# A change to a kernel

A Trainium2 kernel in Tile. Each change is traced through the code before it is run; then its result is given, and at the end why.

## The inputs

From the reference program:

~~~python
D_MODEL = 1024
BATCH = 1
SEQ = 1024
DEPTH = 1
EXPAND = 2
D_INNER = EXPAND * D_MODEL
D_CONV = D_INNER // 2
D_RET = D_INNER - D_CONV
RET_HEADS = 4
RET_QK_DIM = 256
RET_V_DIM = D_RET // RET_HEADS
CONV_WIDTH = 31
CHUNK = 128
ROPE_BASE = 10000.0
NORM_EPS = 1e-6
N_IN = 3 * D_CONV + 2 * RET_HEADS * RET_QK_DIM + 2 * D_RET
kernel_name = "hybrid_conformer_conv_retention_adaln"
_first_inputs = setup_inputs
_narrow_inputs = setup_inputs
_drawn_inputs = setup_inputs
def setup_inputs(seed: int = 0) -> dict:
    key = jax.random.key(seed)
    ks = jax.random.split(key, 16)
    f32 = jnp.float32
    nrm = lambda k, shape, s: jax.random.normal(k, shape, f32) * s
    return {
        "x": nrm(ks[0], (BATCH, SEQ, D_MODEL), 1.0),
        "c": nrm(ks[1], (BATCH, D_MODEL), 1.0),
        "ada_w": nrm(ks[2], (DEPTH, D_MODEL, 3 * D_MODEL), 0.5 * D_MODEL ** -0.5),
        "ada_b": nrm(ks[3], (DEPTH, 3 * D_MODEL), 0.02),
        "norm_g": 1.0 + nrm(ks[4], (DEPTH, D_MODEL), 0.02),
        "w_in": nrm(ks[5], (DEPTH, D_MODEL, N_IN), D_MODEL ** -0.5),
        "conv_w": nrm(ks[6], (DEPTH, CONV_WIDTH, D_CONV), CONV_WIDTH ** -0.5),
        "conv_b": nrm(ks[7], (DEPTH, D_CONV), 0.02),
        "conv_ln_g": 1.0 + nrm(ks[8], (DEPTH, D_CONV), 0.02),
        "conv_ln_b": nrm(ks[9], (DEPTH, D_CONV), 0.02),
        "conv_pw": nrm(ks[10], (DEPTH, D_CONV, D_CONV), D_CONV ** -0.5),
        "ret_gn_g": 1.0 + nrm(ks[11], (DEPTH, D_RET), 0.02),
        "ret_gn_b": nrm(ks[12], (DEPTH, D_RET), 0.02),
        "w_out": nrm(ks[13], (DEPTH, D_INNER, D_MODEL), D_INNER ** -0.5),
        "final_g": 1.0 + nrm(ks[14], (D_MODEL,), 0.02),
    }
def setup_inputs(seed=0):
    import zlib
    import numpy as np
    out = dict(_first_inputs(seed))
    spreads = {}
    factors = {'ada_b': 3.791,
     'norm_g': 8.0,
     'conv_b': 27.429,
     'conv_ln_g': 41.248,
     'conv_ln_b': 39.522,
     'ret_gn_g': 27.845,
     'ret_gn_b': 27.975,
     'final_g': 8.34}
    for name, (base, spread) in spreads.items():
        noise = np.random.default_rng([zlib.crc32(name.encode()), seed]).standard_normal(out[name].shape)
        drawn = base * np.exp(spread * noise) if base else spread * noise
        out[name] = __import__('jax').numpy.asarray(drawn.astype(out[name].dtype))
    for name, factor in factors.items():
        out[name] = (out[name] * factor).astype(out[name].dtype)
    return out
def setup_inputs(seed=0):
    out = dict(_narrow_inputs(seed))
    wider = {'conv_ln_g': 4.64, 'conv_ln_b': 4.65, 'ret_gn_g': 4.6, 'ret_gn_b': 4.6, 'final_g': 3.26}
    for name, times in wider.items():
        mean = out[name].mean()
        out[name] = (mean + times * (out[name] - mean)).astype(out[name].dtype)
    return out
def setup_inputs(seed=0):
    import zlib
    import numpy as np
    out = dict(_drawn_inputs(seed))
    spreads = {}
    factors = {}
    for name, (base, spread) in spreads.items():
        noise = np.random.default_rng([zlib.crc32(name.encode()), seed]).standard_normal(out[name].shape)
        drawn = base * np.exp(spread * noise) if base else spread * noise
        out[name] = __import__('jax').numpy.asarray(drawn.astype(out[name].dtype))
    for name, factor in factors.items():
        out[name] = (out[name] * factor).astype(out[name].dtype)
    return out
~~~

## The kernel

This version passes the check below.

~~~python
from contextlib import ExitStack
import concourse.bass as bass
import concourse.tile as tile
from concourse import mybir
from concourse._compat import with_exitstack
F32 = mybir.dt.float32
F32R = mybir.dt.float32r
AF = mybir.ActivationFunctionType
ALU = mybir.AluOpType
P = 128
S = 1024
D = 1024
H = 4
KT = D // P
TT = S // P
CW = 31
PAD = CW - 1
EPS = 1e-6
TAPS_LATER = 3000
LOADS_EARLIER = 800
PAD_SW = 24
PAD_W = 88
CH = 256
NCH = S // CH
HALF = 512
EARLY = (8, 0, 9, 1)
HK = KT // 2
STD = (22, 23)
PAIRS = ([("b", 10, 11), ("a", 2, 3), ("q", 24, 25), ("b", 12, 13), ("a", 4, 5), ("k", 32, 33), ("b", 14, 15),
          ("a", 6, 7), ("q", 26, 27), ("r", 40, 41), ("k", 34, 35), ("r", 42, 43), ("q", 28, 29), ("g", 16, 17),
          ("k", 36, 37), ("r", 44, 45), ("q", 30, 31), ("r", 46, 47), ("k", 38, 39), ("g", 18, 19), ("g", 20, 21)])
V_C, V_SH, V_SC, V_NG, V_CB, V_LG, V_LB, V_GG, V_GB, V_CW = 0, 8, 16, 24, 32, 40, 48, 56, 64, 72
V_N = V_CW + KT * CW
K_G, K_G2, K_KD = 0, 2 * H, 4 * H
K_N = 6 * H
CHUNK_DECAY = [float((1.0 - 2.0 ** (-5.0 - h)) ** CH) for h in range(H)]
@with_exitstack
def hybrid_layer(ctx: ExitStack, tc: tile.TileContext, x, vec, c_row, ada_ss, ada_g, adab_g, w_e, w_s, w_p, w_v,
                 w_pw, w_out, final_g, cs, masks, kc, ident, out):
    nc = tc.nc
    SUB, ADD, MUL = ALU.subtract, ALU.add, ALU.mult
    const = ctx.enter_context(tc.tile_pool(name="const", bufs=1))
    big = ctx.enter_context(tc.tile_pool(name="big", bufs=1))
    dram = ctx.enter_context(tc.tile_pool(name="dram", bufs=1, space=bass.MemoryType.DRAM))
    mmp = ctx.enter_context(tc.tile_pool(name="mm", bufs=4, space=bass.MemoryType.PSUM))
    d_y = dram.tile([KT, P, S], F32, name="d_y")
    d_cg = dram.tile([KT, P, S], F32, name="d_cg")
    d_yr = dram.tile([KT, P, S], F32, name="d_yr")
    d_yc = dram.tile([KT, P, S], F32, name="d_yc")
    d_a = dram.tile([KT, P, S], F32, name="d_a")
    d_sg = dram.tile([KT, P, S], F32, name="d_sg")
    d_b12 = dram.tile([HK, P, HALF], F32, name="d_b12")
    d_qk = dram.tile([2, H, P, 2, S], F32, name="d_qk")
    d_v = dram.tile([2, P, TT, HALF], F32, name="d_v")
    def split(hi, lo, src, eng=None):
        nc.scalar.copy(hi, src)
        (eng or nc.vector).tensor_tensor(lo, src, hi.bitcast(F32), op=SUB)
    def load_w(src, shape, name, pool, eng=None):
        raw = pool.tile(shape, F32, tag="raw", name=f"raw_{name}", bufs=2)
        nc.sync.dma_start(raw, src)
        hi = pool.tile(shape, F32R, tag="hi", name=f"hi_{name}")
        lo = pool.tile(shape, F32R, tag="lo", name=f"lo_{name}")
        split(hi, lo, raw, eng)
        return hi, lo
    def mm3(ps, lh, ll, rh, rl, start, stop, more=False):
        nc.tensor.matmul(ps, lh, rh, start=start, stop=False, skip_group_check=more)
        nc.tensor.matmul(ps, lh, rl, start=False, stop=False, skip_group_check=more)
        nc.tensor.matmul(ps, ll, rh, start=False, stop=stop, skip_group_check=more)
    def unit(wh, wl, rh, rl, name, halves_first=False, pool=None, tag="mm"):
        ps = [(pool or mmp).tile([P, HALF], F32, tag=tag, name=f"ps_{name}_{i}") for i in range(2)]
        order = [(k, i) for k in range(KT) for i in range(2)]
        if halves_first:
            order.sort(key=lambda o: o[1])
        for k, i in order:
            sl = slice(i * HALF, (i + 1) * HALF)
            mm3(ps[i], wh[:, k], wl[:, k], rh[k][:, sl], rl[k][:, sl], k == 0, k == KT - 1)
        return ps
    vec_t = const.tile([P, V_N], F32, name="vec_t")
    ident_t = const.tile([P, P], F32, name="ident_t")
    kc_t = const.tile([P, K_N], F32, name="kc_t")
    ones_t = const.tile([P, P], F32, name="ones_t")
    nc.vector.memset(ones_t, 1.0)
    mhalf = const.tile([P, 8], F32, name="mhalf")
    nc.vector.memset(mhalf, -0.5)
    cact = const.tile([P, KT], F32, name="cact")
    shift = const.tile([P, KT], F32, name="shift")
    gsc = const.tile([P, KT], F32, name="gsc")
    ysum = const.tile([P, S], F32, name="ysum")
    def col(base, k):
        return vec_t[:, base + k:base + k + 1]
    def bcast_rsqrt(pool, psp, sums, scale, n, rb):
        v = pool.tile([P, n], F32, tag="rs_v", name="rs_v")
        nc.vector.tensor_scalar(v, sums, scale, EPS, op0=MUL, op1=ADD)
        r = pool.tile([P, n], F32, tag="rs_r", name="rs_r")
        nc.gpsimd.tensor_tensor(r, v, mhalf[:, :n], op=ALU.pow)
        for j in range(n):
            dg = pool.tile([P, P], F32, tag="rs_d", name="rs_d", bufs=4)
            nc.vector.tensor_scalar(dg, ident_t, r[:, j:j + 1], None, op0=MUL)
            nc.tensor.matmul(rb[:, j * P:(j + 1) * P], ones_t, dg, start=True, stop=True)
    xts = [big.tile([P, D], F32, tag="big", name=f"xt{t}", bufs=17) for t in range(TT)]
    uh = [big.tile([P, S], F32R, tag="big", name=f"uh{k}", bufs=17) for k in range(KT)]
    ul = [big.tile([P, S], F32R, tag="big", name=f"ul{k}", bufs=17) for k in range(KT)]
    conv_ctx = ctx.enter_context(ExitStack())
    convp = conv_ctx.enter_context(tc.tile_pool(name="conv", bufs=2, side="right"))
    S1, S2 = slice(0, HALF), slice(HALF, S)
    head_ctx = ctx.enter_context(ExitStack())
    whp = head_ctx.enter_context(tc.tile_pool(name="wh", bufs=2))
    hp = head_ctx.enter_context(tc.tile_pool(name="head", bufs=1))
    xs_ctx = ctx.enter_context(ExitStack())
    xs_p = xs_ctx.enter_context(tc.tile_pool(name="xs", bufs=1, side="right"))
    xs_p.tile([P, PAD_SW], F32, name="pads")
    xs = xs_p.tile([P, KT, S], F32, name="xs")
    sw = xs_ctx.enter_context(tc.tile_pool(name="sw", bufs=2, side="right"))
    hps = head_ctx.enter_context(tc.tile_pool(name="headps", bufs=1, space=bass.MemoryType.PSUM))
    def head():
        cbc = hp.tile([P, D], F32, name="cbc")
        junk2 = hp.tile([P, D], mybir.dt.bfloat16, name="junk2")
        junk = hp.tile([P, D], mybir.dt.bfloat16, name="junk")
        scg = hp.tile([P, KT], F32, name="scg")
        def halves(i):
            return slice(i * HALF, (i + 1) * HALF)
        def load_mod(k):
            aw = hp.tile([P, 2, D], F32, tag="aw", name=f"aw{k}", bufs=3)
            nc.sync.dma_start(aw, ada_ss[k])
            return aw
        def load_we(k):
            raw = whp.tile([P, 4 * P], F32, tag="raw", name=f"wer{k}")
            nc.sync.dma_start(raw, w_e[k])
            hi = whp.tile([P, 4 * P], F32R, tag="hi", name=f"weh{k}")
            lo = whp.tile([P, 4 * P], F32R, tag="lo", name=f"wel{k}")
            nc.scalar.copy(hi, raw)
            nc.vector.tensor_tensor(lo, raw, hi.bitcast(F32), op=SUB)
            return hi, lo
        def load_x(t):
            nc.sync.dma_start(xts[t], x[t])
        def norm(t, xt_):
            ms = hp.tile([P, 1], F32, tag="ms", name=f"ms{t}", bufs=3)
            nc.scalar.activation(junk2, xt_, AF.Square, scale=D ** -0.5, accum_out=ms)
            nc.gpsimd.tensor_scalar(ms, ms, EPS, None, op0=ADD)
            nc.gpsimd.tensor_tensor(ms, ms, mhalf[:, 0:1], op=ALU.pow)
            nc.vector.tensor_scalar(xt_, xt_, ms, None, op0=MUL)
            for q in range(2):
                tp = hps.tile([P, 4, P], F32, tag=("paa", "pbb", "pcc", "pdd")[(2 * t + q) % 4], name=f"xp{t}{q}")
                for j in range(4):
                    k = 4 * q + j
                    nc.tensor.transpose(tp[:, j], xt_[:, k * P:(k + 1) * P], ident_t)
                dst = xs[:, 4 * q:4 * q + 4, t * P:(t + 1) * P]
                if q == 0 and t < 7:
                    nc.scalar.copy(dst, tp)
                else:
                    nc.vector.tensor_copy(dst, tp)
        def mod(k, aw):
            m = mg = hp.tile([P, 2], F32, tag="mod", name=f"mod{k}", bufs=2)
            for j in ((1,) if k == 0 else (0, 1)):
                nc.vector.scalar_tensor_tensor(junk, aw[:, j], 1.0, cbc, op0=MUL, op1=MUL, accum_out=m[:, j:j + 1])
            if k == 0:
                m = mmp.tile([P, 2], F32, tag="mm", name="mod0p")
                for c in range(KT):
                    nc.tensor.matmul(m[:, 0:1], aw[:, 0, c * P:(c + 1) * P], cact[:, c:c + 1],
                                     start=c == 0, stop=c == KT - 1)
            nc.scalar.activation(shift[:, k:k + 1], m[:, 0:1], AF.Identity, bias=col(V_SH, k))
            nc.scalar.activation(gsc[:, k:k + 1], mg[:, 1:2], AF.Identity, scale=col(V_NG, k), bias=scg[:, k:k + 1])
        def make_u(k, sl):
            g, b = gsc[:, k:k + 1], shift[:, k:k + 1]
            nc.scalar.activation(uh[k][:, sl], xs[:, k, sl], AF.Identity, scale=g, bias=b)
            nc.scalar.activation(xs[:, k, sl], xs[:, k, sl], AF.Identity, scale=g, bias=b)
            nc.vector.tensor_tensor(ul[k][:, sl], xs[:, k, sl], uh[k][:, sl].bitcast(F32), op=SUB)
        crow = const.tile([1, D], F32, tag="sig", name="crow")
        nc.sync.dma_start(crow, c_row)
        nc.scalar.activation(crow, crow, AF.Silu)
        nc.sync.dma_start(ident_t, ident)
        for t in range(TT):
            load_x(t)
            if t == 1:
                nc.sync.dma_start(vec_t, vec)
                nc.scalar.activation(cact, vec_t[:, V_C:V_C + KT], AF.Silu)
        aw = load_mod(0)
        we = load_we(0)
        for i in range(2):
            cp = hps.tile([P, HALF], F32, tag=("pcc", "pdd")[i], name=f"cp{i}")
            nc.tensor.matmul(cp, ones_t[0:1, :], crow[:, halves(i)], start=True, stop=True)
            nc.vector.tensor_copy(cbc[:, halves(i)], cp)
        nc.vector.tensor_scalar(scg, vec_t[:, V_SC:V_SC + KT], 1.0, None, op0=ADD)
        nc.vector.tensor_tensor(scg, scg, vec_t[:, V_NG:V_NG + KT], op=MUL)
        for t in range(4):
            norm(t, xts[t])
        mod(0, aw)
        make_u(0, halves(0))
        for t in range(4, TT):
            norm(t, xts[t])
        make_u(0, halves(1))
        ps = [[mmp.tile([P, HALF], F32, tag="mm", name=f"ps_e{n}{i}") for i in range(2)] for n in range(2)]
        ps += [[hps.tile([P, HALF], F32, tag=t, name=f"ps_{t}") for t in u] for u in (("pcc", "pbb"), ("paa", "pdd"))]
        def step(k, we, n, i):
            mm3(ps[n][i], we[0][:, n * P:(n + 1) * P], we[1][:, n * P:(n + 1) * P], uh[k][:, halves(i)],
                ul[k][:, halves(i)], k == 0, k == KT - 1)
        for i in range(2):
            for n in range(4):
                step(0, we, n, i)
        for k in range(1, KT):
            aw = load_mod(k)
            we = load_we(k)
            mod(k, aw)
            make_u(k, slice(0, S))
            for n in range(4):
                for i in range(2):
                    step(k, we, n, i)
        raw = hp.tile([P, len(STD), D], F32, tag="aw", name="raw_s", bufs=3)
        nc.sync.dma_start(raw, w_s)
        ws = []
        for j, n in enumerate(STD):
            hi = sw.tile([P, KT, P], F32R, tag="hi", name=f"hi_s{n}")
            lo = sw.tile([P, KT, P], F32R, tag="lo", name=f"lo_s{n}")
            split(hi, lo, raw[:, j].rearrange("p (k c) -> p k c", k=KT))
            ws.append((hi, lo))
        return ps, ws
    def conv_taps(m, ap=None, yp=None):
        with tc.high_priority(offset=-TAPS_LATER):
            if ap is None:
                ap = convp.tile([P, PAD + S], F32, tag="a", name=f"a{m}")
                nc.gpsimd.memset(ap[:, :PAD], 0.0)
                nc.sync.dma_start(ap[:, PAD:], d_a[m])
            y = convp.tile([P, S], F32, tag="y", name=f"y{m}", bufs=1)
            acc = y if yp is None else yp.tile([P, S], F32, tag="y", name=f"yp{m}")
            nc.scalar.activation(acc, ap[:, 0:S], AF.Identity, scale=col(V_CW, m * CW), bias=col(V_CB, m))
            for j in range(1, CW):
                nc.vector.scalar_tensor_tensor(acc, ap[:, j:j + S], col(V_CW, m * CW + j), acc, op0=MUL, op1=ADD)
            if yp is not None:
                nc.scalar.copy(y, acc)
            (nc.gpsimd if yp is None else nc.sync).dma_start(d_y[m], y)
            if m == 0:
                nc.gpsimd.tensor_copy(ysum, y)
            else:
                nc.gpsimd.tensor_tensor(ysum, ysum, y, op=ADD)
    def conv_early(m, ps):
        sg = const.tile([P, S], F32, tag="sig", name=f"sig{m}")
        for i in range(2):
            nc.scalar.activation(sg[:, i * HALF:(i + 1) * HALF], ps[0][i], AF.Sigmoid)
        ap = convp.tile([P, PAD + S], F32, tag="a", name=f"a{m}")
        nc.gpsimd.memset(ap[:, :PAD], 0.0)
        for i in range(2):
            sl = slice(i * HALF, (i + 1) * HALF)
            nc.vector.tensor_tensor(ap[:, PAD + i * HALF:PAD + (i + 1) * HALF], ps[1][i], sg[:, sl], op=MUL)
        return ap
    def values_ps(t, ws, name):
        ps = mmp.tile([P, HALF], F32, tag="mm", name=f"ps_{name}{t}")
        sl = slice(t * P, (t + 1) * P)
        for k in range(KT):
            mm3(ps, uh[k][:, sl], ul[k][:, sl], *ws[k], k == 0, k == KT - 1)
        return ps
    def values_out(g, t, vs, eng):
        eng.dma_start(d_v[g, :, t:t + vs.shape[1]], vs)
    early, w_std = head()
    nc.sync.dma_start(kc_t, kc)
    a_early = [conv_early(0, early[:2]), conv_early(1, early[2:])]
    head_ctx.close()
    one_ctx = ctx.enter_context(ExitStack())
    early_p = one_ctx.enter_context(tc.tile_pool(name="early", bufs=1, reuse_waits="tile"))
    pools = {"a": early_p}
    for tag, dt, bufs in (("rawa", F32, 3), ("rawb", F32, 3), ("sum", F32, 3), ("pha", F32R, 2), ("pla", F32R, 2)):
        early_p.tile([P, HK, P], dt, tag=tag, name=f"first_{tag}", bufs=bufs)
    tpool = one_ctx.enter_context(tc.tile_pool(name="t", bufs=1, reuse_waits="tile"))
    th = {i: tpool.tile([P, HK, HALF], F32R, name=f"th{i}") for i in (2, 3, 4)}
    tl = {i: tpool.tile([P, HK, HALF], F32R, name=f"tl{i}") for i in (2, 3, 4)}
    for k in range(HK):
        x11, x12, x21, x22 = xs[:, k, S1], xs[:, k, S2], xs[:, k + HK, S1], xs[:, k + HK, S2]
        nc.sync.dma_start(d_b12[k], x12)
        nc.vector.tensor_tensor(x11, x12, x11, op=SUB)
        nc.vector.tensor_tensor(x12, x22, x12, op=SUB)
        nc.vector.tensor_tensor(x22, x22, x11, op=SUB)
        nc.vector.tensor_tensor(x21, x21, x22, op=SUB)
        split(th[2][:, k], tl[2][:, k], x22)
        split(th[3][:, k], tl[3][:, k], x12)
        split(th[4][:, k], tl[4][:, k], x21)
    def parts(pools, src, p, n):
        tag, bufs = ("a", 2) if n in ("11", "12") else ("b", 5)
        hi = pools[tag].tile([P, HK, P], F32R, tag="ph" + tag, name=f"ph{p}_{n}", bufs=bufs)
        lo = pools[tag].tile([P, HK, P], F32R, tag="pl" + tag, name=f"pl{p}_{n}", bufs=bufs)
        nc.scalar.copy(hi, src)
        nc.gpsimd.tensor_tensor(lo, src, hi.bitcast(F32), op=SUB)
        return hi, lo
    def blocks(p, pools):
        raw = {}
        for i, b in enumerate(("11", "12", "21", "22")):
            raw[b] = early_p.tile([P, HK, P], F32, tag="rawa" if i < 2 else "rawb", name=f"pr{p}_{b}", bufs=3)
            nc.sync.dma_start(raw[b], w_p[p, i])
        def sum_(n, a, b, op, out=None):
            out = early_p.tile([P, HK, P], F32, tag="sum", name=f"sm{p}_{n}", bufs=3) if out is None else out
            nc.gpsimd.tensor_tensor(out, a, b, op=op)
            return out
        o = {"11": parts(pools, raw["11"], p, "11"), "12": parts(pools, raw["12"], p, "12")}
        s3 = sum_("s3", raw["11"], raw["21"], SUB)
        s1 = sum_("s1", raw["21"], raw["22"], ADD, raw["21"])
        s2 = sum_("s2", s1, raw["11"], SUB)
        yield o, {"s2": s2, "s1": s1, "s3": s3, "22": raw["22"]}
        s4 = sum_("s4", raw["12"], s2, SUB)
        yield s4
    first_blocks = blocks(0, pools)
    first_parts = next(first_blocks)
    def gate_out(n, ps):
        cg = const.tile([P, S], F32, tag="sig", name=f"cg{n}")
        for i in range(2):
            nc.scalar.activation(cg[:, i * HALF:(i + 1) * HALF], ps[i], AF.Silu)
        nc.scalar.dma_start(d_cg[n - 16], cg)
    for j, n in enumerate(STD):
        ps = unit(*w_std[j], uh, ul, f"s{n}")
        if j == 0:
            gate_out(n, ps)
    for k in range(HK):
        split(uh[k][:, S2], ul[k][:, S2], xs[:, k, S1])
    xs_ctx.close()
    with tc.tile_pool(name="one", bufs=1, reuse_waits="tile") as op_, \
            tc.tile_pool(name="oneps", bufs=1, space=bass.MemoryType.PSUM) as ops:
        pools["b"] = op_
        def operands(p):
            g = first_blocks if p == 0 else blocks(p, pools)
            o, rest = first_parts if p == 0 else next(g)
            if p == 0:
                gate_out(n, ps)
            for b in ("s2", "s1", "s3"):
                o[b] = parts(pools, rest[b], p, b)
            o["s4"] = parts(pools, next(g), p, "s4")
            o["22"] = parts(pools, rest["22"], p, "22")
            return o
        for m in range(2):
            conv_taps(m, a_early[m], ops)
        def quarter(j):
            def of(k):
                if j == "11":
                    return uh[k][:, S1], ul[k][:, S1]
                if j == "21":
                    return uh[k + HK][:, S1], ul[k + HK][:, S1]
                if j == "22":
                    return uh[k + HK][:, S2], ul[k + HK][:, S2]
                if j == "t1":
                    return uh[k][:, S2], ul[k][:, S2]
                i = int(j[1])
                return th[i][:, k], tl[i][:, k]
            return of
        def product(ps, op, j, start, stop):
            mv = quarter(j)
            for k in range(HK):
                rh, rl = mv(k)
                mm3(ps, op[0][:, k], op[1][:, k], rh, rl, start and k == 0, k == HK - 1, not start or not stop)
        sigs = {}
        cs_t = op_.tile([P, 2, S], F32, name="cs_t")
        turned = {}
        def rotary(which, m, i, src, n):
            sl = slice(i * HALF, (i + 1) * HALF)
            cos, sin = cs_t[:, 0, sl], cs_t[:, 1, sl]
            key = (m // 2, i)
            if key not in turned:
                dst = op_.tile([P, 2, HALF], F32, tag="ro", name=f"ro{n}", bufs=2)
                t = op_.tile([P, HALF], F32, tag="sn", name=f"rt{n}", bufs=5)
                nc.vector.tensor_tensor(dst[:, m % 2], src, cos, op=MUL)
                nc.vector.tensor_tensor(t, src, sin, op=MUL)
                turned[key] = dst, t
                return
            dst, t = turned.pop(key)
            if m % 2:
                nc.vector.tensor_tensor(dst[:, 1], src, cos, op=MUL)
                nc.vector.tensor_tensor(src, src, sin, op=MUL)
                nc.vector.tensor_tensor(dst[:, 0], dst[:, 0], src, op=SUB)
                nc.vector.tensor_tensor(dst[:, 1], dst[:, 1], t, op=ADD)
            else:
                nc.vector.tensor_tensor(dst[:, 0], src, cos, op=MUL)
                nc.vector.tensor_tensor(src, src, sin, op=MUL)
                nc.vector.tensor_tensor(dst[:, 1], dst[:, 1], src, op=ADD)
                nc.vector.tensor_tensor(dst[:, 0], dst[:, 0], t, op=SUB)
            nc.sync.dma_start(d_qk["qk".index(which), (m - 24) // 2 % H][:, :, sl], dst)
        def consume(kind, m, i, src, n):
            sl = slice(i * HALF, (i + 1) * HALF)
            if kind in "qk":
                rotary(kind, m, i, src, n)
                return
            if kind == "a":
                sg = sigs.pop((m, i))
                nc.vector.tensor_tensor(sg, src, sg, op=MUL)
                nc.sync.dma_start(d_a[m][:, sl], sg)
                return
            dst = op_.tile([P, HALF], F32, tag="sg" if kind == "b" else "sn", name=f"o{n}", bufs=4 if kind == "b" else 5)
            nc.scalar.activation(dst, src, AF.Sigmoid if kind == "b" else AF.Silu)
            if kind == "b":
                sigs[m - 8, i] = dst
            else:
                nc.sync.dma_start((d_sg[m - 40] if kind == "r" else d_cg[m - 16])[:, sl], dst)
        def snap(ps, n):
            sn = op_.tile([P, HALF], F32, tag="sn", name=f"sn{n}", bufs=5)
            nc.scalar.copy(sn, ps)
            return sn
        def pair(p, kind, m1, m2):
            o = operands(p)
            a = mmp.tile([P, HALF], F32, tag="mm", name=f"pa{p}")
            product(a, o["11"], "11", True, False)
            c1 = snap(a, f"{p}c")
            d = mmp.tile([P, HALF], F32, tag="mm", name=f"pd{p}")
            product(d, o["12"], "21", True, True)
            nc.vector.tensor_tensor(d, d, c1, op=ADD)
            consume(kind, m1, 0, d, f"{p}11")
            yield
            product(a, o["s2"], "t2", False, False)
            u2 = snap(a, f"{p}u2")
            b = ops.tile([P, HALF], F32, tag="b", name=f"pb{p}", bufs=2)
            product(b, o["s1"], "t1", True, False)
            c5 = snap(b, f"{p}c5")
            product(a, o["s3"], "t3", False, False)
            nc.vector.tensor_tensor(c5, a, c5, op=ADD)
            consume(kind, m2, 1, c5, f"{p}22")
            yield
            product(a, o["22"], "t4", False, True)
            consume(kind, m2, 0, a, f"{p}21")
            product(b, o["s4"], "22", False, True)
            nc.vector.tensor_tensor(b, b, u2, op=ADD)
            consume(kind, m1, 1, b, f"{p}12")
            yield
        last = None
        for p in range(len(PAIRS) + 1):
            now = pair(p, *PAIRS[p]) if p < len(PAIRS) else None
            if now is not None:
                next(now)
            if p == 0:
                nc.sync.dma_start(cs_t, cs)
            if last is not None:
                next(last)
                kind, *ms = PAIRS[p - 1]
                for m in ms if kind == "a" else ():
                    conv_taps(m, None, ops if m < KT - 1 else None)
            if now is not None:
                next(now)
            last = now
        for k in range(HK):
            x12 = op_.tile([P, HALF], F32, tag="sn", name=f"x12_{k}", bufs=5)
            nc.sync.dma_start(x12, d_b12[k])
            split(uh[k][:, S2], ul[k][:, S2], x12)
        ws = []
        for k in range(KT):
            raw = early_p.tile([P, HALF], F32, tag="raw" + "ab"[k % 2], name=f"wv0{k}", bufs=3)
            nc.sync.dma_start(raw, w_v[0, k // 2][:, k % 2])
            hi, lo = (t[:, k % HK] for t in ((th[2], tl[2]), (th[3], th[4]))[k // HK])
            split(hi, lo, raw, nc.gpsimd)
            ws.append((hi, lo))
        for t in range(0, TT, 2):
            vs = op_.tile([P, 2, HALF], F32, tag="ro", name=f"vs0{t}", bufs=2)
            for i in range(2):
                ps = values_ps(t + i, ws, "v0")
                if t + 2 < TT:
                    nc.scalar.copy(vs[:, i], ps)
                else:
                    nc.vector.tensor_copy(vs[:, i], ps)
            values_out(0, t, vs, nc.gpsimd)
    one_ctx.close()
    conv_ctx.close()
    pad_p = ctx.enter_context(tc.tile_pool(name="pad", bufs=1, side="right"))
    pad_p.tile([P, PAD_W], F32, name="padw")
    wpool = ctx.enter_context(tc.tile_pool(name="w", bufs=4, side="right", reuse_waits="tile"))
    fo = ctx.enter_context(tc.tile_pool(name="fo", bufs=1, side="right", reuse_waits="tile"))
    with tc.tile_pool(name="ret", bufs=1, reuse_waits="tile") as rp, \
            tc.tile_pool(name="retps", bufs=1, space=bass.MemoryType.PSUM) as rps:
        for tag, n, dt, bufs in (("mask", 3 * P, F32, 1), ("q", HALF, F32, 2), ("k", HALF, F32, 2), ("v", HALF, F32, 2),
                                 ("sg", HALF, F32, 2), ("vch", HALF, F32R, 2), ("vcl", HALF, F32R, 2),
                                 ("vs", HALF, F32, 3), ("state", HALF, F32, 1), ("sth", HALF, F32R, 2),
                                 ("stl", HALF, F32R, 2), ("ob", HALF, F32, 2), ("rn", CH, F32, 2), ("yn", CH, F32, 2),
                                 ("sh", 3 * P, F32R, 2), ("sl", 3 * P, F32R, 2), ("sm", 3 * P, F32, 1),
                                 ("gap", P, F32, 1), ("ktl", HALF, F32R, 2)):
            rp.tile([P, n], dt, tag=tag, name=f"first_{tag}", bufs=bufs)
        def ln_squares():
            negmu = const.tile([P, S], F32, tag="sig", name="negmu")
            for i in range(2):
                sl = slice(i * HALF, (i + 1) * HALF)
                mu = mmp.tile([P, HALF], F32, tag="mm", name=f"mu{i}")
                nc.tensor.matmul(mu, ones_t, ysum[:, sl], start=True, stop=True)
                nc.scalar.mul(negmu[:, sl], mu, -1.0 / D)
            for m in range(KT):
                yt = fo.tile([P, S], F32, tag="yt", name=f"ys{m}", bufs=2)
                nc.sync.dma_start(yt, d_y[m])
                nc.vector.tensor_tensor(yt, yt, negmu, op=ADD)
                nc.sync.dma_start(d_y[m], yt)
                if m == 0:
                    nc.scalar.activation(ysum, yt, AF.Square)
                else:
                    sq = fo.tile([P, S], F32, tag="xh", name=f"sq{m}", bufs=2)
                    nc.scalar.activation(sq, yt, AF.Square)
                    nc.vector.tensor_tensor(ysum, ysum, sq, op=ADD)
        def ln_scale():
            var = mmp.tile([P, TT], F32, tag="mm", name="var")
            for t in range(TT):
                nc.tensor.matmul(var[:, t:t + 1], ysum[:, t * P:(t + 1) * P], ones_t[:, 0:1], start=True, stop=True)
            rstd = const.tile([P, TT], F32, name="rstd")
            nc.vector.tensor_scalar(rstd, var, 1.0 / D, EPS, op0=MUL, op1=ADD)
            nc.gpsimd.tensor_tensor(rstd, rstd, mhalf, op=ALU.pow)
            rbs = const.tile([P, S], F32, tag="sig", name="rbs")
            for i in range(2):
                rb = mmp.tile([P, HALF], F32, tag="mm", name=f"rb{i}")
                for j in range(4):
                    dg = fo.tile([P, P], F32, tag="rs_d", name=f"rs_d{i}{j}", bufs=4)
                    nc.vector.tensor_scalar(dg, ident_t, rstd[:, 4 * i + j:4 * i + j + 1], None, op0=MUL)
                    nc.tensor.matmul(rb[:, j * P:(j + 1) * P], ones_t, dg, start=True, stop=True)
                nc.scalar.copy(rbs[:, i * HALF:(i + 1) * HALF], rb)
            return rbs
        w_v1 = []
        def values(ts):
            if not w_v1:
                for j in range(4):
                    hi, lo = load_w(w_v[1, j], [P, 2, HALF], f"v1{j}", wpool)
                    w_v1.extend((hi[:, i], lo[:, i]) for i in range(2))
            for t in ts:
                vs = rp.tile([P, 1, HALF], F32, tag="vs", name=f"vs{t}", bufs=3)
                nc.scalar.copy(vs[:, 0], values_ps(t, w_v1, "v1"))
                values_out(1, t, vs, nc.scalar)
        def retention(h):
            state = st_h = st_l = None
            mask_t = rp.tile([P, 3 * P], F32, tag="mask", name=f"mask{h}")
            with tc.high_priority(offset=LOADS_EARLIER):
                nc.sync.dma_start(mask_t, masks[:, h])
            for c in range(NCH):
                ts = slice(c * CH, (c + 1) * CH)
                n = f"{h}{c}"
                def chunk(tag, src):
                    hi = rp.tile([P, 2, CH], F32R, tag=tag + "h", name=f"{tag}h{n}", bufs=2)
                    lo = rp.tile([P, 2, CH], F32R, tag=tag + "l", name=f"{tag}l{n}", bufs=2)
                    split(hi, lo, src)
                    return hi, lo
                def load_c(tag, src):
                    t = rp.tile([P, 2, CH], F32, tag=tag, name=f"{tag}{n}", bufs=2)
                    with tc.high_priority(offset=LOADS_EARLIER):
                        nc.sync.dma_start(t, src)
                    return t
                q, k = (load_c("qk"[i], d_qk[i, h][:, :, ts]) for i in range(2))
                sg = load_c("sg", d_sg[2 * h:2 * h + 2, :, ts].rearrange("d p s -> p d s"))
                vh, vl = chunk("vc", load_c("v", d_v[h // 2, :, 2 * c:2 * c + 2, h % 2 * 2 * P:(h % 2 + 1) * 2 * P]))
                if c < NCH - 1:
                    kth = rp.tile([P, 2, 2 * P], F32R, tag="kth", name=f"kth{n}", bufs=2)
                    ktl = rp.tile([P, 2, 2 * P], F32R, tag="ktl", name=f"ktl{n}", bufs=2)
                    kps = rps.tile([P, 2, 2 * P], F32, tag="up", name=f"kp{n}")
                    for j in range(2):
                        kp = kps[:, j]
                        for d in range(2):
                            nc.tensor.transpose(kp[:, d * P:(d + 1) * P],
                                                k[:, d, j * P:(j + 1) * P], ident_t)
                        kd = kc_t[:, K_KD + 2 * h + j:K_KD + 2 * h + j + 1]
                        nc.scalar.activation(kth[:, j], kp, AF.Copy, scale=kd)
                        nc.vector.scalar_tensor_tensor(ktl[:, j], kp, kd, kth[:, j].bitcast(F32), op0=MUL, op1=SUB)
                kh, kl = chunk("kc", k)
                qh, ql = chunk("qc", q)
                sp = rps.tile([P, 3 * P], F32, tag="sp", name=f"sp{n}")
                for d in range(2):
                    mm3(sp[:, 0:CH], kh[:, d, 0:P], kl[:, d, 0:P], qh[:, d], ql[:, d], d == 0, d == 1)
                for d in range(2):
                    mm3(sp[:, CH:CH + P], kh[:, d, P:CH], kl[:, d, P:CH], qh[:, d, P:CH], ql[:, d, P:CH],
                        d == 0, d == 1)
                sm = rp.tile([P, 3 * P], F32, tag="sm", name=f"sm{n}")
                nc.vector.tensor_tensor(sm, sp, mask_t, op=MUL)
                sh = rp.tile([P, 3 * P], F32R, tag="sh", name=f"sh{n}", bufs=2)
                sl_ = rp.tile([P, 3 * P], F32R, tag="sl", name=f"sl{n}", bufs=2)
                split(sh, sl_, sm)
                op = rps.tile([P, 2, 2 * P], F32, tag="op", name=f"op{n}")
                mm3(op[:, 0], sh[:, 0:P], sl_[:, 0:P], vh[:, 0], vl[:, 0], True, False)
                mm3(op[:, 1], sh[:, P:CH], sl_[:, P:CH], vh[:, 0], vl[:, 0], False, False)
                mm3(op[:, 1], sh[:, CH:CH + P], sl_[:, CH:CH + P], vh[:, 1], vl[:, 1], False, c == 0)
                if c > 0:
                    for i in range(2):
                        for d in range(2):
                            mm3(op[:, i], qh[:, d, i * P:(i + 1) * P], ql[:, d, i * P:(i + 1) * P],
                                st_h[:, d], st_l[:, d], False, i == 1 and d == 1)
                if c < NCH - 1:
                    up = rps.tile([P, 2, 2 * P], F32, tag="up", name=f"up{n}")
                    for d in range(2):
                        for j in range(2):
                            mm3(up[:, d], kth[:, j, d * P:(d + 1) * P], ktl[:, j, d * P:(d + 1) * P],
                                vh[:, j], vl[:, j], j == 0, j == 1)
                    if c == 0:
                        state = rp.tile([P, 2, 2 * P], F32, tag="state", name=f"state{h}")
                        nc.vector.tensor_copy(state, up)
                    else:
                        nc.vector.scalar_tensor_tensor(state, state, CHUNK_DECAY[h], up, op0=MUL, op1=ADD)
                    st_h = rp.tile([P, 2, 2 * P], F32R, tag="sth", name=f"sth{n}", bufs=2)
                    st_l = rp.tile([P, 2, 2 * P], F32R, tag="stl", name=f"stl{n}", bufs=2)
                    split(st_h, st_l, state)
                ob = rp.tile([P, 2, 2 * P], F32, tag="ob", name=f"ob{n}", bufs=2)
                nc.scalar.copy(ob, op)
                st6 = rp.tile([P, 2, 6], F32, tag="st6", name=f"st6{n}", bufs=2)
                mv = rp.tile([P, 2, 2], F32, tag="mv", name=f"mv{n}", bufs=2)
                for i in range(2):
                    nc.vector.bn_stats(st6[:, i], ob[:, i])
                    nc.vector.bn_aggr(mv[:, i], st6[:, i])
                rs = rp.tile([P, 2], F32, tag="rs", name=f"rs{n}", bufs=2)
                nb = rp.tile([P, 2], F32, tag="nb", name=f"nb{n}", bufs=2)
                nc.gpsimd.tensor_tensor(rs, mv[:, :, 1], kc_t[:, K_G2 + 2 * h:K_G2 + 2 * h + 2], op=MUL)
                nc.gpsimd.tensor_scalar(rs, rs, EPS, None, op0=ADD)
                nc.gpsimd.tensor_tensor(rs, rs, mhalf[:, :2], op=ALU.pow)
                nc.gpsimd.tensor_tensor(rs, rs, kc_t[:, K_G + 2 * h:K_G + 2 * h + 2], op=MUL)
                nc.vector.scalar_tensor_tensor(nb, mv[:, :, 0], -1.0, rs, op0=MUL, op1=MUL)
                tp = rps.tile([P, 2, CH], F32, tag="tr", name=f"tp{n}")
                for i in range(2):
                    rn = rp.tile([P, 2 * P], F32, tag="rn", name=f"rn{n}{i}", bufs=2)
                    nc.scalar.activation(rn, ob[:, i], AF.Identity, scale=rs[:, i:i + 1], bias=nb[:, i:i + 1])
                    for d in range(2):
                        nc.tensor.transpose(tp[:, d, i * P:(i + 1) * P], rn[:, d * P:(d + 1) * P], ident_t)
                for d in range(2):
                    yn = rp.tile([P, CH], F32, tag="yn", name=f"yn{n}{d}", bufs=2)
                    nc.scalar.activation(yn, tp[:, d], AF.Identity, scale=col(V_GG, 2 * h + d),
                                         bias=col(V_GB, 2 * h + d))
                    nc.vector.tensor_tensor(sg[:, d], sg[:, d], yn, op=MUL)
                (nc.gpsimd if h == H - 1 else nc.sync).dma_start(d_yr[2 * h:2 * h + 2, :, ts].rearrange("d p s -> p d s"), sg)
        def norm_z(m):
            yt = fo.tile([P, S], F32, tag="yt", name=f"yt{m}", bufs=2)
            nc.sync.dma_start(yt, d_y[m])
            nc.vector.tensor_tensor(yt, yt, rbs, op=MUL)
            nc.scalar.activation(yt, yt, AF.Silu, scale=col(V_LG, m), bias=col(V_LB, m))
            hi = big.tile([P, S], F32R, tag="big", name=f"zh{m}", bufs=17)
            lo = big.tile([P, S], F32R, tag="big", name=f"zl{m}", bufs=17)
            split(hi, lo, yt)
            return hi, lo
        zh, zl = [None] * KT, [None] * KT
        for h in range(H):
            retention(h)
            if h == 0:
                ln_squares()
            if h < 2:
                values(range(h * HK, (h + 1) * HK))
            if h == 1:
                rbs = ln_scale()
                for m in range(KT):
                    zh[m], zl[m] = norm_z(m)
    def pointwise(m):
        ps = unit(*load_w(w_pw[m], [P, KT, P], f"pw{m}", wpool), zh, zl, f"pw{m}")
        cg = fo.tile([P, S], F32, tag="xh", name=f"cgl{m}", bufs=2)
        nc.sync.dma_start(cg, d_cg[m])
        for i in range(2):
            sl = slice(i * HALF, (i + 1) * HALF)
            nc.vector.tensor_tensor(cg[:, sl], ps[i], cg[:, sl], op=MUL)
        nc.sync.dma_start(d_yc[m], cg)
    gate = const.tile([P, D], F32, name="gate")
    def gate_step(k):
        raw = fo.tile([P, D], F32, tag="yt", name=f"ag{k}", bufs=2)
        nc.sync.dma_start(raw, ada_g[k])
        if k == 0:
            nc.vector.tensor_scalar(gate, raw, cact[:, 0:1], None, op0=MUL)
        else:
            nc.vector.scalar_tensor_tensor(gate, raw, cact[:, k:k + 1], gate, op0=MUL, op1=ADD)
    with tc.tile_pool(name="fin", bufs=1, reuse_waits="tile") as fp, \
            tc.tile_pool(name="finps", bufs=4, space=bass.MemoryType.PSUM) as fps:
        for m in range(KT):
            pointwise(m)
        def load_r(f, pool, tag, bufs):
            raw = fp.tile([P, D], F32, tag="rw", name=f"wo{f}", bufs=2)
            nc.sync.dma_start(raw, w_out[f])
            hi = pool.tile([P, D], F32R, tag=tag, name=f"woh{f}", bufs=bufs)
            lo = pool.tile([P, D], F32R, tag=tag, name=f"wol{f}", bufs=bufs)
            split(hi, lo, raw)
            return hi, lo
        def load_y(src, t, n):
            return load_w(src[:, :, t * P:(t + 1) * P].rearrange("f p s -> p f s"), [P, KT, P], f"{n}{t}", wpool)
        w_r = [load_r(KT + f, fp, "r2", 16) for f in range(KT)]
        fgt = fp.tile([P, D], F32, name="fgt")
        nc.sync.dma_start(fgt, final_g.broadcast_to([P, D]))
        def accumulate(ps, w, y, sl, start):
            for k in range(KT):
                mm3(ps, y[0][:, k], y[1][:, k], w[k][0][:, sl], w[k][1][:, sl], start and k == 0,
                    not start and k == KT - 1)
        def both(t):
            return [fps.tile([P, HALF], F32, tag="o", name=f"ps_o{t}_{i}") for i in range(2)]
        def half(ps, w, y, start):
            for k in range(KT):
                for i in range(2):
                    sl = slice(i * HALF, (i + 1) * HALF)
                    mm3(ps[i], y[0][:, k], y[1][:, k], w[k][0][:, sl], w[k][1][:, sl], start and k == 0,
                        not start and k == KT - 1)
        def finish(t, parts):
            h1 = fo.tile([P, D], F32, tag="xh", name=f"h1{t}", bufs=2)
            nc.sync.dma_start(h1, x[t])
            sq2 = fp.tile([P, 4], F32, tag="sq2", name=f"sq2_{t}", bufs=2)
            r = fp.tile([P, 1], F32, tag="fr", name=f"fr{t}", bufs=2)
            last = t == TT - 1
            for i, (ps, sl) in enumerate(parts):
                n = sl.stop - sl.start
                g = fp.tile([P, HALF], F32, tag="t2", name=f"g{t}{i}", bufs=2)
                nc.vector.tensor_tensor(g[:, :n], ps(), gate[:, sl], op=MUL)
                nc.vector.tensor_tensor(h1[:, sl], h1[:, sl], g[:, :n], op=ADD)
                nc.scalar.activation(g[:, :n], h1[:, sl], AF.Square, scale=D ** -0.5, accum_out=sq2[:, i:i + 1])
                if last and i < 2:
                    nc.vector.tensor_tensor(h1[:, sl], h1[:, sl], fgt[:, sl], op=MUL)
                if last and i == 1:
                    nc.vector.scalar_tensor_tensor(sq2[:, 3:4], sq2[:, 0:1], EPS, sq2[:, 1:2], op0=ADD, op1=ADD)
            if not last:
                nc.vector.scalar_tensor_tensor(r, sq2[:, 0:1], EPS, sq2[:, 1:2], op0=ADD, op1=ADD)
                nc.gpsimd.tensor_tensor(r, r, mhalf[:, 0:1], op=ALU.pow)
                nc.vector.scalar_tensor_tensor(h1, h1, r, fgt, op0=MUL, op1=MUL)
                nc.sync.dma_start(out[t], h1)
                return
            cuts = [sl for _, sl in parts]
            nc.gpsimd.tensor_tensor(r, sq2[:, 3:4], sq2[:, 2:3], op=ADD)
            nc.gpsimd.tensor_tensor(r, r, mhalf[:, 0:1], op=ALU.pow)
            nc.scalar.activation(h1[:, cuts[0]], h1[:, cuts[0]], AF.Copy, scale=r)
            nc.scalar.dma_start(out[t, :, cuts[0]], h1[:, cuts[0]])
            nc.vector.scalar_tensor_tensor(h1[:, cuts[2]], h1[:, cuts[2]], r, fgt[:, cuts[2]], op0=MUL, op1=MUL)
            nc.vector.tensor_scalar(h1[:, cuts[1]], h1[:, cuts[1]], r, None, op0=MUL)
            nc.sync.dma_start(out[t, :, HALF:D], h1[:, HALF:D])
        halves2 = [slice(0, HALF), slice(HALF, D)]
        first = []
        for t in range(2):
            ps = both(t)
            half(ps, w_r, load_y(d_yr, t, "yr"), True)
            first.append(ps)
        w_c = [load_r(f, big, "big", 17) for f in range(KT)]
        for t in range(TT - 1):
            if t < 2:
                ps = first[t]
            else:
                ps = both(t)
                half(ps, w_r, load_y(d_yr, t, "yr"), True)
            half(ps, w_c, load_y(d_yc, t, "yc"), False)
            if t == 0:
                for k in range(KT):
                    gate_step(k)
                agb = fo.tile([P, D], F32, tag="yt", name="agb", bufs=2)
                nc.sync.dma_start(agb, adab_g.broadcast_to([P, D]))
                for i in range(2):
                    sl = slice(i * HALF, (i + 1) * HALF)
                    gp = mmp.tile([P, HALF], F32, tag="mm", name=f"gp{i}")
                    nc.tensor.matmul(gp, ones_t, gate[:, sl], start=True, stop=True)
                    nc.vector.tensor_tensor(gate[:, sl], gp, agb[:, sl], op=ADD)
            finish(t, [(lambda q=q: q, sl) for q, sl in zip(ps, halves2)])
        t = TT - 1
        yr, yc = load_y(d_yr, t, "yr"), load_y(d_yc, t, "yc")
        def part(sl, i):
            def of():
                ps = fps.tile([P, HALF], F32, tag="o", name=f"ps_ol_{i}")[:, :sl.stop - sl.start]
                accumulate(ps, w_r, yr, sl, True)
                accumulate(ps, w_c, yc, sl, False)
                return ps
            return of
        cuts = [slice(0, HALF), slice(HALF, HALF + CH), slice(HALF + CH, D)]
        finish(t, [(part(sl, i), sl) for i, sl in enumerate(cuts)])
def _layout(inp):
    import numpy as np
    def a(n):
        return np.asarray(inp[n])
    c = np.ascontiguousarray
    x = a("x")[0]
    ada_w, ada_b = a("ada_w")[0], a("ada_b")[0]
    w_in, w_out = a("w_in")[0], a("w_out")[0]
    conv_w = a("conv_w")[0]
    def cols(v):
        return v.reshape(KT, P).T
    vec = np.concatenate(
        [cols(a("c")[0]), cols(ada_b[:D]), cols(ada_b[D:2 * D]), cols(a("norm_g")[0]), cols(a("conv_b")[0]),
         cols(a("conv_ln_g")[0]), cols(a("conv_ln_b")[0]), cols(a("ret_gn_g")[0]), cols(a("ret_gn_b")[0]),
         conv_w.reshape(CW, KT, P).transpose(2, 1, 0).reshape(P, KT * CW)], axis=1)
    def mtiles(w):
        n = w.shape[1] // P
        return w.reshape(KT, P, n, P).transpose(2, 1, 0, 3)
    w_m = mtiles(np.concatenate([w_in[:, :5 * D], w_in[:, 6 * D:]], axis=1))
    w_v = w_in[:, 5 * D:6 * D].reshape(4, 2, P, 2, HALF).transpose(3, 0, 2, 1, 4)
    ada_ss = c(ada_w[:, :2 * D].reshape(D, 2, KT, P).transpose(2, 3, 1, 0))
    ada_ss[0, :, 0] = ada_w[:, :P].reshape(KT, P, P).transpose(1, 0, 2).reshape(P, D)
    f4 = np.float32
    inv = (f4(1.0) / np.power(f4(10000.0), np.linspace(0.0, 1.0, P, dtype=f4))).astype(f4)
    theta = (np.arange(S, dtype=f4)[None, :] * inv[:, None]).astype(np.float64)
    cs = np.stack([np.cos(theta), np.sin(theta)], axis=1).astype(f4)
    masks = np.zeros((P, H, 3 * P))
    kc = np.zeros((P, K_N))
    p = np.arange(P)
    for h in range(H):
        g = 1.0 - 2.0 ** (-5.0 - h)
        i = np.arange(CH)
        masks[:, h, :CH] = np.where(i[None, :] >= p[:, None], g ** -(p[:, None] + 1.0) / 16.0, 0.0)
        masks[:, h, CH:] = np.where(p[None, :] >= p[:, None], g ** -(p[:, None] + P + 1.0) / 16.0, 0.0)
        for b in range(2):
            kc[:, K_G + 2 * h + b] = g ** (p + b * P + 1.0)
            kc[:, K_G2 + 2 * h + b] = g ** (2.0 * (p + b * P + 1.0))
            kc[:, K_KD + 2 * h + b] = g ** (CH - 1.0 - p - b * P) / 16.0
    return {
        "x": c(x.reshape(TT, P, D)),
        "vec": c(vec),
        "c_row": c(a("c")),
        "ada_ss": ada_ss,
        "ada_g": c(ada_w[:, 2 * D:].reshape(KT, P, D)),
        "adab_g": c(ada_b[2 * D:].reshape(1, D)),
        "w_e": c(np.stack([w_m[n] for n in EARLY], axis=2).transpose(1, 0, 2, 3).reshape(KT, P, 4 * P)),
        "w_p": c(np.stack([[w_m[n][:, j:j + HK] for n in ms for j in (0, HK)] for _, *ms in PAIRS])),
        "w_s": c(np.stack([w_m[n].reshape(P, D) for n in STD], axis=1)),
        "w_v": c(w_v),
        "w_pw": c(mtiles(a("conv_pw")[0])),
        "w_out": c(w_out.reshape(2 * KT, P, D)),
        "final_g": c(a("final_g").reshape(1, D)),
        "cs": c(cs),
        "masks": c(masks.astype(f4)),
        "kc": c(kc.astype(f4)),
        "ident": np.eye(P, dtype=f4),
    }
def kernel(**inputs):
    import numpy as _np
    import concourse.bacc as _bacc
    import concourse.tile as _tile
    from concourse import mybir as _mybir
    from concourse.bass_utils import run_bass_kernel_spmd as _run
    nc = _bacc.Bacc("TRN2", target_bir_lowering=False, num_devices=1, dynamic_dma_scratch_size=1024)
    arrays = _layout(inputs)
    args = {}
    for name, arr in arrays.items():
        args[name] = nc.dram_tensor(name, arr.shape, _mybir.dt.from_np(arr.dtype), kind="ExternalInput").ap()
    args["out"] = nc.dram_tensor("out", (TT, P, D), F32, kind="ExternalOutput").ap()
    with _tile.TileContext(nc, schedule_with_timeline_sim=True) as tc:
        hybrid_layer(tc, **args)
    r = _run(nc, [arrays], core_ids=[0])
    return r.results[0]["out"].reshape(1, S, D)
~~~

## The check

Each version is built for the chip and then run in the instruction-level simulator with its race detector on. The run must end, and the outputs must be finite and agree with the reference within bounds. A version can fail by a data race, a semaphore race, a deadlock, NaN or inf, wrong values, a read of memory that it has not written, or a refusal by the build. The simulator fills memory that was never written with NaN and refuses most reads of bytes that still belong to an earlier tile. Tile gives a tile its slot at its first write; tiles of one tag take their slots in the order in which the code first writes them, while other ready work may be reordered; a deadlock over slots is found when the kernel is built. The race detector takes semaphore waits and drains, with what follows from them, as order. Queue order serves between TensorE's matmuls and transposes, except in the row-tile case below; on another engine it does not order a compute instruction's write after an earlier compute instruction's read, whatever the distance. It also counts as data races, when nothing orders them, two engines on one PSUM bank and 32-partition quadrant, reads included; two matmuls from different row tiles of one tiling mode into one bank and quadrant; and two Pool instructions in which different Q7 cores both read or both write the same 16 partitions, the cores being counted from each operand's start partition. A wait on an engine's compute instruction covers its earlier compute instructions. Most reads of SBUF or PSUM bytes last written under another tensor's name are refused, padding included.

## Change 1, to the kernel above

~~~diff
--- before.py
+++ after.py
@@ -18,6 +18,7 @@
 EPS = 1e-6
 TAPS_LATER = 3000
 LOADS_EARLIER = 800
+AHEAD = 4
 PAD_SW = 24
 PAD_W = 88
 CH = 256
@@ -615,11 +616,13 @@
         for h in range(H):
             retention(h)
             if h == 0:
+                values(range(1))
                 ln_squares()
-            if h < 2:
-                values(range(h * HK, (h + 1) * HK))
+                values(range(1, HK))
             if h == 1:
+                values(range(HK, HK + 1))
                 rbs = ln_scale()
+                values(range(HK + 1, TT))
                 for m in range(KT):
                     zh[m], zl[m] = norm_z(m)
     def pointwise(m):
@@ -659,7 +662,8 @@
                 mm3(ps, y[0][:, k], y[1][:, k], w[k][0][:, sl], w[k][1][:, sl], start and k == 0,
                     not start and k == KT - 1)
         def both(t):
-            return [fps.tile([P, HALF], F32, tag="o", name=f"ps_o{t}_{i}") for i in range(2)]
+            pool, tag = (fps, "o") if t % 4 < 2 else (mmp, "mm")
+            return [pool.tile([P, HALF], F32, tag=tag, name=f"ps_o{t}_{i}") for i in range(2)]
         def half(ps, w, y, start):
             for k in range(KT):
                 for i in range(2):
@@ -698,13 +702,13 @@
             nc.sync.dma_start(out[t, :, HALF:D], h1[:, HALF:D])
         halves2 = [slice(0, HALF), slice(HALF, D)]
         first = []
-        for t in range(2):
+        for t in range(AHEAD):
             ps = both(t)
             half(ps, w_r, load_y(d_yr, t, "yr"), True)
             first.append(ps)
         w_c = [load_r(f, big, "big", 17) for f in range(KT)]
         for t in range(TT - 1):
-            if t < 2:
+            if t < AHEAD:
                 ps = first[t]
             else:
                 ps = both(t)
~~~

### Trace

1. The hunks in order.
 - Hunk 1 adds `AHEAD = 4`, a Python constant, and touches no memory.
 - Hunk 2 splits the `values` calls in the `for h in range(H)` loop around `ln_squares()` and `ln_scale()`. It touches `mm` PSUM slots, `vs` slots, `w_v1` in `wpool`, `uh`/`ul` and `d_v[1]`.
 - Hunk 3 makes `both(t)` choose `fps`/`"o"` for t % 4 < 2 and `mmp`/`"mm"` otherwise. It touches two PSUM pools of four slots each.
 - Hunk 4 runs the look-ahead loop over `range(AHEAD)` rather than 2, and the main loop uses `first[t]` for t < 4. It touches `raw`/`hi`/`lo` slots of `wpool`, the PSUM slots of hunk 3 and `d_yr`.

2. Hunk 2, index coverage. With HK = 4 and TT = 8, h = 0 calls `values(range(1))` (t = 0) and `values(range(1, HK))` (t = 1, 2, 3). h = 1 calls `values(range(HK, HK + 1))` (t = 4) and `values(range(HK + 1, TT))` (t = 5, 6, 7). All eight row blocks of `d_v[1]` are written once. The reader is `load_c("v", d_v[h // 2, ...])` with h // 2 = 1, first at h = 2, and that code comes after both groups. The DRAM tile gives the dependency, so coverage holds.

3. Hunk 2, weights. `if not w_v1:` now fires in the first call, before `ln_squares`. It takes four `hi` and four `lo` slots of `wpool` (bufs=4) and keeps them until `values` of t = 7. Does anything between ask `wpool` for a slot? `ln_squares` and `ln_scale` use `fo`, `const` and `mmp` only; `retention` uses `rp` and `rps`. The next `load_w` is in `pointwise`, after the last `values`. No cycle arises there.

4. Hunk 2, PSUM. The order of the `mm` tag at h = 0 becomes ps_v10, mu0, mu1, ps_v11, ps_v12, ps_v13. ps_v10 is released by `nc.scalar.copy(vs[:, 0], ...)`, and mu0 and mu1 by `nc.scalar.mul(negmu...)`. At h = 1 it is ps_v14, var, rb0, rb1, ps_v15, ps_v16, ps_v17. `var` is read by the `rstd` tensor_scalar, and rb0 and rb1 by `nc.scalar.copy(rbs...)`. None of those readers depends on a later `mm` tile, so each wait ends.

5. Hunk 2, the `big` tag. The zh and zl tiles of `norm_z` take slots after xts, uh and ul; they need slots of uh and ul freed. Could `norm_z(0)` now precede a reader of uh? `values(range(HK + 1, TT))` is still before `for m in range(KT): zh[m], zl[m] = norm_z(m)`, so every access to uh and ul, matmuls included, is traced earlier, and the release waits only on those. The `sig` tag has negmu and then rbs in one slot, in the same order as before. `rbs` is assigned before `norm_z` uses it. Hunk 2 is sound.

6. Hunk 3, bank total. `mmp` has four slots of one bank; `finps` has four; the `retps` pool closed with its `with` block. Eight banks in all are in use, which is what PSUM has per the Trainium skill's PSUM page, and no tile is larger than HALF fp32 = 2 KiB. Each output is its own bank, so groups that stay open across the halves do not clear one another's bits.

7. Hunks 3 and 4, the look-ahead loop by hand.
 - t = 0: 0 % 4 = 0, `fps`, slots o0 and o1, ps_o0_0 and ps_o0_1.
 - t = 1: `fps`, slots o2 and o3.
 - t = 2: 2 % 4 = 2, `mmp`, ps_o2_0 and ps_o2_1 take two `mm` slots.
 - t = 3: `mmp`, ps_o3_0 and ps_o3_1 take the other two `mm` slots.
 Pointwise tiles used `mm` before; their reader `nc.vector.tensor_tensor(cg[:, sl], ps[i], cg[:, sl], op=MUL)` frees them, so these four first writes can happen. After the loop all four `mm` slots hold open sums from `half(ps, w_r, ..., True)`. Each has a further write, `half(ps, w_c, ..., False)`, and a read in `finish(t, ...)`, still to come at t = 2 and t = 3.

8. Who else asks for tag `mm` after this? In the main loop at t = 0: `gp = mmp.tile([P, HALF], F32, tag="mm", name=f"gp{i}")`, written by `nc.tensor.matmul(gp, ones_t, gate[:, sl], start=True, stop=True)`. The first writes of the tag run in code order: ps_o2_0, ps_o2_1, ps_o3_0, ps_o3_1, gp0, gp1. With bufs=4, gp0 needs one of the four preceding tiles released.

9. Can any of the four be released before gp0? ps_o2_0 and ps_o2_1 are read only in `finish(2, ...)`: `nc.vector.tensor_tensor(g[:, :n], ps(), gate[:, sl], op=MUL)`. The `gate` read there is the tile last written, in code order, by `nc.vector.tensor_tensor(gate[:, sl], gp, agb[:, sl], op=ADD)`. That write reads gp. The same holds for ps_o3_0 and ps_o3_1 in `finish(3, ...)`.
 For ps_o2_0 the chain is: gp0 waits for its release; the release waits for the multiply of `finish(2)` on `gate[:, 0:512]`; that multiply waits for the add from gp0. For ps_o2_1 and ps_o3_1, which use `gate[:, 512:1024]`, the add is from gp1; gp1's first write comes after gp0's in the tag, so the chain closes through gp0 as well.

10. Does some reordering escape? Writing gp earlier would need gp0 ahead of ps_o2_0 in the tag, but the tag's first writes follow the code, and the gp code stands after the look-ahead loop. The gp tiles cannot go to `fps`, since they name `mmp`. Releasing ps_o2_0 before its reader is not possible. Before the change only t = 0 and 1 were ahead, both in `fps`, so `mm` was free for gp; that is what made the old order work. The cycle holds for every schedule.

11. The remaining places, briefly. `load_y` in the look-ahead takes `hi`/`lo` slots for yr0 to yr3 and each is released after its `half`, so four slots suffice. t = 4 and 5 go to `fps`, after `finish(0)` and `finish(1)`; t = 6 goes to `mmp` after `finish(2)`; the last block's `part` uses `fps` after t = 4 and 5. These close by themselves, but those after the look-ahead stand behind the first `gate`. The reads of `d_yr` for t = 2 and 3 come after `retention`, whose stores are traced earlier.

12. Weighing. Hunk 2 is sound and the PSUM total fits. The one fault is the slot cycle between `gp0` and the four `mm` tiles of t = 2 and t = 3, certain on any order, and a slot deadlock is found when the kernel is built, ahead of any value or race. The forecast is a deadlock.

Verdict before the run: it deadlocks (chance of passing: 3 in 100).

### Result

The version deadlocked.

~~~text
DeadlockException: Deadlock detected!
Tile h12_7892 (needed by I-7893, InstDMACopy from kernel.py::675) is waiting for a slot of tag 'xh' of pool 'fo' (bufs=2); all of that tag's slots are held by h10_7752, h11_7822.
Tile gp0_7746 (needed by I-7747, InstMatmult from kernel.py::725) is waiting for a slot of tag 'mm' of pool 'mm' (bufs=4); all of that tag's slots are held by ps_o2_0_7506, ps_o2_1_7507, ps_o3_0_7562, ps_o3_1_7563.
Tile ps_o4_0_7978 (needed by I-7986, InstMatmult from kernel.py::67) is waiting for a slot of tag 'o' of pool 'finps' (bufs=4); all of that tag's slots are held by ps_o0_0_7394, ps_o0_1_7395, ps_o1_0_7450, ps_o1_1_7451.
Tile hi_yr6_8234 (needed by I-8236, InstTensorCopy from kernel.py::57) is waiting for a slot of tag 'hi' of pool 'w' (bufs=4); all of that tag's slots are held by hi_yc4_8036, hi_yc5_8162, hi_yr4_7982, hi_yr5_8108.
Tile raw_yr7_8356 (needed by I-8357, InstDMACopy from kernel.py::61) is waiting for a slot of tag 'raw' of pool 'w' (bufs=2); all of that tag's slots are held by raw_yc6_8286, raw_yr6_8232.
If the tiles on a line above must be live at the same time, raise bufs= for their tag or give some of them another tag.
  line 808, in kernel: with _tile.TileContext(nc, schedule_with_timeline_sim=True) as tc:
~~~

## Trying a fix

Steps 8 and 9 found it: `gp0_7746` waits on tag `mm` (bufs=4), held by `ps_o2_0`, `ps_o2_1`, `ps_o3_0` and `ps_o3_1`. The `xh`, `o`, `hi` and `raw` lines follow. The `gp` tiles must precede `ps_o2_0`; moving the gate block keeps `AHEAD = 4`.

~~~diff
--- before.py
+++ after.py
@@ -707,13 +707,5 @@
             half(ps, w_r, load_y(d_yr, t, "yr"), True)
             first.append(ps)
-        w_c = [load_r(f, big, "big", 17) for f in range(KT)]
-        for t in range(TT - 1):
-            if t < AHEAD:
-                ps = first[t]
-            else:
-                ps = both(t)
-                half(ps, w_r, load_y(d_yr, t, "yr"), True)
-            half(ps, w_c, load_y(d_yc, t, "yc"), False)
-            if t == 0:
+            if t == 1:
                 for k in range(KT):
                     gate_step(k)
@@ -725,4 +717,12 @@
                     nc.tensor.matmul(gp, ones_t, gate[:, sl], start=True, stop=True)
                     nc.vector.tensor_tensor(gate[:, sl], gp, agb[:, sl], op=ADD)
+        w_c = [load_r(f, big, "big", 17) for f in range(KT)]
+        for t in range(TT - 1):
+            if t < AHEAD:
+                ps = first[t]
+            else:
+                ps = both(t)
+                half(ps, w_r, load_y(d_yr, t, "yr"), True)
+            half(ps, w_c, load_y(d_yc, t, "yc"), False)
             finish(t, [(lambda q=q: q, sl) for q, sl in zip(ps, halves2)])
         t = TT - 1
~~~

`gp0` and `gp1` now follow only pointwise tiles in `mm`, and their adds free them without any output sum. The four look-ahead tiles then find slots, and `finish` has its gate. Slot counts and space stay the same; the `yt` tiles still follow `norm_z`. The remaining risk is a fault in the split `values` calls or the later rotation that the build refusal hid; the recount shows none. Chance of passing: 89 in 100.

The patched version passed the check.

The run confirms that no slot cycle remains and that the values hold; the patched version was not run on a chip. The patch cures the fault. It gives up the t = 3 sums' independence of the `gate` adds. "must precede `ps_o2_0`" is too strong: placing the block after t = 2 also leaves two slots. "follow only pointwise tiles" is false: `rb` and `values` tiles precede those.

## Why change 1 failed

The rule that decides the case comes from the stated check: the tiles of one tag are first written in code order, so a tile cannot overtake holders whose last reader needs its result. Before the change `both` used only `fps`, so no open output sum could hold a slot of the tag that the `gp` lines use.

On a chip. The build stops while the instructions are being ordered, so no program exists and nothing reaches a chip.

The trace in hindsight. The forecast was right, and by the real cause. Steps 7 to 9 decided it, and they hold.

The recount agrees: eight row blocks of `d_v[1]`, eight banks, two `mm` slots for each of t = 2 and t = 3.

Step 10 rested on the stated first-write order, and the message bears it out. The patched version keeps `AHEAD = 4`, the `values` split and the two-pool `both`, so the closings of steps 2 to 6 and of step 11, its count for yr0 to yr3 included, stand in a run that passed the check. The run took these parts together and tested none of them alone.

To carry over. When look-ahead sums move into a shared PSUM tag, count the slots held open across the loop and find the next tile of that tag in code order. If the final reader of every holder depends on that tile, at least one slot must stay free for it, or its first write must come in the code before the holders fill the tag, or it must take another tag that has a slot for it.
